# A change to a kernel

A Trainium2 kernel in raw Bass. Each change is traced through the code before it is run; then its result is given, and at the end why.

## The inputs

From the reference program:

~~~python
D_MODEL = 2048
BATCH = 1
SEQ = 256
DEPTH = 1
CHUNK = 64
Q_BLOCK = 2 * CHUNK
MIX_WIDTH = D_MODEL
ATTN_WIDTH = MIX_WIDTH // 2
ATTN_HEADS = 8
ATTN_HEAD_DIM = ATTN_WIDTH // ATTN_HEADS
LRU_WIDTH = MIX_WIDTH - ATTN_WIDTH
LRU_BLOCKS = 8
LRU_BLOCK_DIM = LRU_WIDTH // LRU_BLOCKS
CONV_WIDTH = 4
LRU_C = 8.0
OFF_Q = 0
OFF_K = OFF_Q + ATTN_WIDTH
OFF_V = OFF_K + ATTN_WIDTH
OFF_F = OFF_V + ATTN_WIDTH
OFF_LX = OFF_F + ATTN_HEADS
OFF_LY = OFF_LX + LRU_WIDTH
IN_COLS = OFF_LY + LRU_WIDTH
PEER_HEADS = 8
PEER_N_KEYS = 128
PEER_N_EXPERTS = PEER_N_KEYS * PEER_N_KEYS
PEER_QUERY_DIM = 256
PEER_HALF = PEER_QUERY_DIM // 2
PEER_TOPK = 16
PEER_TOKEN_BLOCK = 128
N_ADA = 6
EPS = 1e-6
DEPTH_2 = 2
N_A = DEPTH_2 // 2
N_B = DEPTH_2 - N_A
SSM_WIDTH = D_MODEL
SSM_GROUP = 16
SSM_GROUPS = SSM_WIDTH // SSM_GROUP
SSM_STATE = 64
N_HEADS = 16
N_KV = 4
HPG = N_HEADS // N_KV
HEAD_DIM = D_MODEL // N_HEADS
ATT_WIDTH = N_HEADS * HEAD_DIM
N_BRANCH = 3
CMP_LEN = 32
CMP_STRIDE = 16
def setup_inputs(seed=0):
    out = dict(first_inputs(seed))
    for name, value in second_inputs(seed + 1).items():
        if name != "x":
            out[name + "_2"] = value
    return out
def setup_inputs(seed=0):
    import zlib
    import numpy as np
    out = dict(_drawn_inputs(seed))
    spreads = {}
    factors = {'conv_b': 3.9,
     'lru_b_a': 8.0,
     'lru_b_x': 8.0,
     'g_attn_out': 2.811,
     'norm_g_2': 8.0,
     'mod_b_2': 8.0,
     'ssm_lam_re_2': 8.0,
     'ssm_b_re_2': 2.834,
     'ssm_b_im_2': 2.784,
     'ssm_c_re_2': 2.868,
     'ssm_c_im_2': 2.815,
     'ssm_b_glu_2': 8.0,
     'kv_norm_g_2': 8.0,
     'kv_mod_b_2': 8.0,
     'cmp_pe_2': 23.472,
     'cmp_b1_2': 39.889,
     'cmp_b2_2': 64.0,
     'final_norm_g_2': 8.179}
    for name, (base, spread) in spreads.items():
        noise = np.random.default_rng([zlib.crc32(name.encode()), seed]).standard_normal(out[name].shape)
        drawn = base * np.exp(spread * noise) if base else spread * noise
        out[name] = __import__('jax').numpy.asarray(drawn.astype(out[name].dtype))
    for name, factor in factors.items():
        out[name] = (out[name] * factor).astype(out[name].dtype)
    return out
~~~

## The kernel

This version passes the check below. Parts that the changes do not touch are left out, as marked.

~~~python
import concourse.bass as bass
from concourse import mybir
from contextlib import ExitStack
import numpy as np
F32 = mybir.dt.float32
F32R = mybir.dt.float32r
BF16 = mybir.dt.bfloat16
U32 = mybir.dt.uint32
I32 = mybir.dt.int32
ALU = mybir.AluOpType
ACT = mybir.ActivationFunctionType
AX = mybir.AxisListType.X
P = 128
T = 256
D = 2048
KT = D // P
R = 4
HEADS = 8
SCALE = float(P) ** -0.5
EPS = 1e-6
NEG = -1e30
LOW = -3.0e38
LRU_C = 8.0
TOPK = 16
SLOTS = HEADS * TOPK
NQ = 4
QW = P // NQ
KV = 4
HPG = 4
NCMP = (T - 32) // 16 + 1
CMP_L = 32
PAIRS = 64
MAGIC = 12582912.0
TWO_PI = 6.283185
HALF_PI = 1.5707963
STAGES = dict(shift_scale=(4, 8, 0, 2), heads=(8, HEADS, 5, 3), w_out=(20, 2, 8, 12), topk=(20, 2, 12, 0),
              tail=(8, 1, 8, 0), hots=(4, 4, 4, 0), early=(16, 4, 8, 7), peer=(24, 12, 16, 8), ssm=(4, 8, 4, 0), glu=(20, 1, 16, 4), ssm_out=(8, 2, 8, 0), kv=(8, 3, 8, 0),
              nsa=(16, KV, 16, 0), w_o=(8, 2, 8, 0))
STREAM = [(name, b * n) for name, (b, n, _, _) in STAGES.items()]
CHUNK0, GEMM0, VEC0 = {}, {}, {}
_c = _g = _v = 0
for _name, (_b, _n, _gb, _vb) in STAGES.items():
    CHUNK0[_name], GEMM0[_name], VEC0[_name] = _c, _g, _v
    _c, _g, _v = _c + _b * _n, _g + _gb * _n, _v + _vb * _n
def use_of(stage, i, pos):
    return CHUNK0[stage] // R + (STAGES[stage][0] // R) * i + pos // R
VEC = [("b_ada", 96), ("b_mod2", 128), ("g_mix", 16), ("g_ffn", 16),
       ("g_final", 16), ("g_merge", 16), ("g_l0", 16), ("g_l1", 16), ("g_kv", 16), ("g_final2", 16),
       ("conv_w", 32), ("conv_b", 8), ("lru_b_a", 8), ("lru_b_x", 8), ("lru_lambda", 8), ("ssm_d", 16),
       ("b_glu", 16), ("cmp_b1", 2), ("cmp_b2", 2), ("cmp_pe", 64), ("lam_re", 64), ("lam_im", 64)]
VOFF = {}
for _name, _n in VEC:
    VOFF[_name] = sum(n for m, n in VEC if m in VOFF)
NVEC = sum(n for _, n in VEC)
def build(nc, a):
    ctx = ExitStack()
    with ctx:
        def sb(name, shape, dt=F32):
            return ctx.enter_context(nc.sbuf_tensor(name, shape, dt))
        def sem(name):
            return ctx.enter_context(nc.semaphore(name))
        ring = sb("ring", [P, R, KT, P])
        x = sb("x", [P, KT, T])
        H = sb("H", [P, KT, T])
        G = sb("G", [P, 8, T])
        early_g = sb("early_g", [P, 4, T])
        vec = sb("vec", [P, NVEC])
        mod_ab = sb("mod_ab", [P, 2, 224])
        mod = mod_ab[:, 0]
        sums = sb("sums", [P, R, 2])
        gain = sb("gain", [P, 5, KT])
        cond = sb("cond", [P, D])
        cst = sb("cst", [P, 2])
        ident = sb("ident", [P, P])
        ones = sb("ones", [P, T])
        iota_t = sb("iota_t", [P, T])
        cmp_neg = sb("cmp_neg", [P, 2, NCMP])
        cmp_one = sb("cmp_one", [P, 2, NCMP])
        in16 = sb("in16", [P, 8])
        par16 = sb("par16", [P, 2])
        in64 = sb("in64", [P, 2])
        neg64 = sb("neg64", [P, 2])
        ident16 = sb("ident16", [P, P], BF16)
        causal16 = sb("causal16", [P, P], BF16)
        iota16b = sb("iota16b", [P, P], BF16)
        var = sb("var", [P, 2, T])
        sd = sb("sd", [P, 2, T])
        rstd = sb("rstd", [P, 2, T])
        NA = 18800
        arena = sb("arena", [P, NA])
        banks = [ctx.enter_context(nc.psum_tensor(f"bank{i}", [P, 512], F32)) for i in range(4)]
        WA = ctx.enter_context(nc.psum_tensor("work_a", [P, 512], F32))
        WB = ctx.enter_context(nc.psum_tensor("work_b", [P, 512], F32))
        WC = ctx.enter_context(nc.psum_tensor("work_c", [P, 512], F32))
        def V(name, n=None):
            o = VOFF[name]
            return vec[:, o:o + (n or dict(VEC)[name])]
        class Region:
            def __init__(self, at=0):
                self.at = at
            def __call__(self, *shape, parts=P, dt=None):
                n = int(np.prod(shape))
                v = arena[0:parts, self.at:self.at + n]
                self.at += n
                assert self.at <= NA, self.at
                if dt is not None:
                    v = v.bitcast(dt)
                if len(shape) == 1:
                    return v
                names = "abcdef"[:len(shape)]
                return v.rearrange(f"p ({' '.join(names)}) -> p {' '.join(names)}",
                                   **{k: s for k, s in zip(names[1:], shape[1:])})
        r = Region()
        M = r(KT, T)
        Qh, Kh, VTh = r(T), r(T), r(T)
        LX = r(T + 4)
        LY = r(T)
        Vr = r(2, P)
        Pr = r(3, P)
        PT = r(3, P)
        xc, rg, ig, ut, at_, t1, t2, gx = [r(T) for _ in range(8)]
        gate_w = r(2, P)
        w_f = Region(18568)(KT, 8)
        rowmax, rowsum, rowrec = r(2), r(2), r(2)
        sp8, lam_t = r(2, 8), r(3, 8)
        fl = r(6, T, parts=8)
        cm = r(2, T, parts=8)
        SQ = Region(14472)(KT, T)
        itmp = Region(14472)(T, dt=I32)
        b_f = sb("b_f", [8, 1])
        r = Region()
        cols = r(2, T)
        parts = arena[:, 2 * T:7 * T // 2].bitcast(BF16).rearrange("p (a b) -> p a b", a=3)
        r.at = 7 * T // 2
        weight = var[:, 0]
        eqB = [var[:, 0, P * k:P * k + P].bitcast(BF16).rearrange("p (b c) -> p b c", c=QW) for k in range(2)]
        Wd = r(2, QW, T)
        GL = rstd
        hotA = [h.bitcast(BF16).rearrange("p (b c) -> p b c", b=8)
                for h in (arena[:, r.at:r.at + 512], sd[:].rearrange("p a b -> p (a b)"))]
        r.at += 512
        hotB = arena[:, r.at:r.at + 768].bitcast(BF16).rearrange("p (a b k c) -> p a b k c", a=2, b=8, k=3)
        r.at += 768
        assert r.at <= NA
        r = Region(5 * T)
        k12 = r(2, HEADS, P)
        Qp = r(2, T)
        S4 = r(4, P)
        v1f, v2f = r(TOPK), r(TOPK)
        i1u, i2u = r(TOPK, dt=U32), r(TOPK, dt=U32)
        i1f, i2f = r(TOPK), r(TOPK)
        cand = r(TOPK, TOPK)
        vs = r(TOPK)
        ic, ich, icl = r(TOPK, dt=U32), r(TOPK, dt=U32), r(TOPK, dt=U32)
        chf, clf = r(TOPK), r(TOPK)
        hot1, hot2 = r(TOPK, TOPK), r(TOPK, TOPK)
        picked = r(3, 2, HEADS, TOPK)
        pmax, psum_, prec = r(2, HEADS), r(2, HEADS), r(2, HEADS)
        r = Region()
        Y = r(KT, T)
        SZ = r(KT, T)
        BB = r(2, KT, 64)
        theta = r(PAIRS + 4)
        mag = r(PAIRS)
        disc = arena[:, 2 * KT * T:r.at]
        CC = r(2, PAIRS, 16)
        ssm_at = r.at
        Bst = r(2, 2, 2, 64)
        Cst = r(2, 2, 4, 2, 16)
        Us = r(2, T)
        tab = cond[:].rearrange("p (a b c d) -> p a b c d", a=2, b=2, c=2)
        ph, rn, Wr = sd, rstd, var
        P1, P2 = r(2, T), r(2, T)
        Z = r(2, 2, T)
        Q1, Q2 = r(2, T), r(2, T)
        X = r(2, 2, T)
        glt = P1
        r = Region()
        bl = r(2, KT, 64)
        bst_ = r(KT)
        br_ = r(2, KT, 64)
        pst = r(PAIRS)
        pe_ = [r(PAIRS) for _ in range(3)]
        e = [r(KT, 64) for _ in range(3)]
        assert r.at <= 2 * KT * T
        r = Region(ssm_at - 2 * PAIRS * 16)
        e += [r(KT, 64) for _ in range(4)]
        assert r.at <= 14472
        r = Region()
        KVT = r(6 * KV, T)
        VR = r(KV, 2, 2, P)
        VCr = r(KV, P, parts=16)
        KC, VCt = r(KV, NCMP), r(KV, NCMP)
        wg = r(KT, 48)
        GT = r(2, 48)
        nsa_at = r.at
        W1 = r(CMP_L, P)
        W2 = r(2, P)
        GC = r(KV * NCMP)
        b1e = r(2)
        r = Region(nsa_at)
        O = r(KT, T)
        Qg = r(HPG, T)
        Vg = r(2, 2, P)
        VCg = r(P, parts=16)
        Pn = r(2, 3, P)
        Pc = r(2, NCMP)
        PTn = r(2, 3, P)
        PTc = r(2, P, parts=16)
        SZn = cond[:, 0:2 * 3 * T].rearrange("p (a b c) -> p a b c", a=2, b=3)
        ot = r(3, T)
        mx, sm, rc = r(6), r(6), r(6)
        slot_loaded = [sem(f"slot{i}_loaded") for i in range(R)]
        slot_free = [sem(f"slot{i}_free") for i in range(R)]
        bank_free = [sem(f"bank{i}_free") for i in range(4)]
        early_stored = [sem(f"early{i}_stored") for i in range(4)]
        stage_end = sem("stage_end")
        params = sem("params_loaded")
        x_loaded = sem("x_loaded")
        S = {}
        def s(name):
            if name not in S:
                S[name] = sem(name)
            return S[name]
        for name in ("consts_ready cond_ready norm_src prod_ready biased merged_scaled "
                     "disc_e disc_f disc_saved lam_ready cond_loaded disc_loaded w1b_used "
                     "squares_ready sums_ready var_ready sd_ready scaled_ready f_in_psum f_ready "
                     "log1p_ready cum_ready gatew_loaded qk_ready vt_ready cm_ready scores_ready negmax_ready "
                     "exps_ready probs_ready xc_ready gates_in_psum lru_u_ready lru_t_ready lru_sq_ready "
                     "ly_ready lru_done vrows_in_psum vrows_ready pt_in_psum pt_ready attn_in_psum attn_ready "
                     "k_loaded peerq_ready s_in_psum s_ready vs_ready vs_exp picked_ready cols_in_psum hot_ready "
                     "hot_used wd_copied early_gelu gelu_ready g_ready ssm_loaded disc_a disc_b disc_c disc_done "
                     "masks_built u_ready bu_in_psum bu_read phase_ready frac_ready table_ready z_ready q_ready "
                     "y_pair gelu_free glu_free y_read y_gelu sig_ready w1_loaded kv_ready vr_in_psum vr_ready "
                     "b1e_ready cmp_gelu cmp2_in_psum kc_ready vc_in_psum gt_in_psum vg_ready q_ready2 "
                     "sn_in_psum negmax2 exps2 probs2 ptn_in_psum ptn_ready on_in_psum sz_ready combined "
                     "out_ready stored").split():
            s(name)
        block = ctx.enter_context(nc.Block())
        def meet(eng, state):
            eng.drain().then_inc(stage_end, 1)
            state[0] += 4
            eng.wait_ge(stage_end, state[0])
        def norm_groups(g):
            return [(j, 0 if g == 1 or j < 2 else 1) for j in range(4)]
        GRANTED = dict(pe=('gates_in_psum', 's_in_psum', 'on_in_psum'), act=('attn_ready', 'pt_ready', 'lru_u_ready'),
                       dve=('lru_done', 's_ready', 'g_ready', 'combined'))
        NORMS = dict(mix=0, merged=1, ffn=2, final=3, l0=4, l1=5, final2=6)
        def loaded(eng, stage, i, pos):
            eng.wait_ge(slot_loaded[pos % R], 16 * (use_of(stage, i, pos) + 1))
        def product(eng, stage, i, pos):
            eng.wait_ge(slot_free[pos % R], use_of(stage, i, pos) + 1)
        @block.sync
        def _(sp):
            def load(stage, i, pos, src, first=False):
                if not first:
                    sp.wait_ge(slot_free[pos % R], use_of(stage, i, pos))
                sp.dma_start(ring[:, pos % R], src).then_inc(slot_loaded[pos % R], 16)
            def plain(stage, src, at=0):
                body, n = STAGES[stage][0:2]
                with sp.Fori(0, n) as i:
                    for pos in range(body):
                        load(stage, i, pos, src[at + body * i + pos])
            sp.dma_start(x[:], a["x"]).then_inc(x_loaded, 16)
            for pos in range(4):
                load("shift_scale", 0, pos, a["w_ada"][pos], first=True)
            with sp.Fori(1, 8) as i:
                for pos in range(4):
                    load("shift_scale", i, pos, a["w_ada"][4 * i + pos])
            sp.wait_ge(stage_end, 4)
            with sp.Fori(0, HEADS) as i:
                load("heads", i, 0, a["w_in"][5 * i])
                sp.wait_ge(s("gates_in_psum"), i + 1)
                sp.dma_start(gate_w, a["gate_w"][i]).then_inc(s("gatew_loaded"), 16)
                for pos in range(1, 5):
                    load("heads", i, pos, a["w_in"][5 * i + pos])
                for pos in range(3):
                    load("heads", i, 5 + pos, a["w_ada"][32 + 3 * i + pos])
            with sp.Fori(0, 2) as i:
                for m in range(4):
                    for k, pos in enumerate((0, 1, 2, 3, 4)):
                        src = a["w_out"][8 * i + 2 * m + k // 2] if k in (0, 2) else \
                            a["w_ada"][56 + 12 * i + 3 * m + (0, 0, 0, 1, 2)[k]]
                        load("w_out", i, 5 * m + pos, src)
            with sp.Fori(0, 2) as i:
                for h in range(4):
                    for k in range(2):
                        load("topk", i, 5 * h + k, a["w_q"][8 * i + 2 * h + k])
                    for k in range(2):
                        load("topk", i, 5 * h + 2 + k, a["w_ada"][80 + 8 * i + 2 * h + k])
                    load("topk", i, 5 * h + 4, a["peer_u"][4 * i + h])
            for pos in range(8):
                load("tail", 0, pos, a["peer_u"][8 + pos])
            with sp.Fori(0, 4) as i:
                for pos in range(4):
                    load("hots", i, pos, a["peer_u"][16 + 4 * i + pos])
            for g in range(4):
                for pos in ((1, 2, 3, 0) if g == 0 else (0, 1, 2, 3)) + tuple(range(4, 16)):
                    if pos == 0:
                        for b in range(4):
                            sp.wait_ge(early_stored[b], 16 + 16 * 8)
                    src = a["early_u"][g] if pos == 0 else \
                        a["peer_v"][8 * g + pos // 2] if pos % 2 else a["w_mod2"][7 * g + pos // 2 - 1]
                    load("early", g, pos, src)
            with sp.Fori(0, 12) as g:
                for half, name in enumerate(("peer_u", "peer_v")):
                    for m in range(4):
# ... lines 308 to 324 left out
        def _(pe):
# ... lines 326 to 328 left out
            def gemm(stage, i, pos, out, bank, need=None, rhs=H, halves=(0, 1)):
                if need is not None:
                    pe.wait_ge(bank_free[bank], need + 1)
                if 0 in halves:
                    loaded(pe, stage, i, pos)
                for half in halves:
                    for k in range(8 * half, 8 * half + 8):
                        last = mm(out, ring[:, pos % R, k, :], rhs[:, k, :], start=(k == 0), stop=(k == KT - 1))
                if 1 in halves:
                    last.then_inc(slot_free[pos % R], 1)
            def gemm_v(stage, i, g, n_, pos, bank, need):
                pe.wait_ge(bank_free[bank], need + 1)
                loaded(pe, stage, i, pos)
                columns = ring[:, pos % R].rearrange("p k n -> p (k n)").rearrange("p (k n) -> p k n", k=8)
                for dd in range(2):
                    out = banks[bank][:, T * dd:T * dd + T]
                    for k in range(8):
                        if n_ == 0 and dd == 0:
                            pe.wait_ge(s("g_ready"), 8 * g + k + 2)
                        last = mm(out, columns[:, k, P * dd:P * dd + P], G[:, k, :], start=(k == 0), stop=(k == 7))
                last.then_inc(slot_free[pos % R], 1)
            def norm_sums(name, groups=1):
                n = NORMS[name]
                for j, g in norm_groups(groups):
                    pe.wait_ge(s("squares_ready"), 4 * n + j + 1)
                    for k in range(4):
                        t = 4 * j + k
                        last = mm(WA[:, g * T:(g + 1) * T], ones[:, 0:P], SQ[:, t, :],
                                  start=(t % (KT // groups) == 0), stop=(t % (KT // groups) == KT // groups - 1))
                last.then_inc(s("sums_ready"), 1)
            def plain(stage, rhs=H):
                body, n = STAGES[stage][0:2]
                with pe.Fori(0, n) as i:
                    for g in range(body):
                        gemm(stage, i, g, banks[g % 4][:, 0:T], g % 4, uses[g % 4] + body // 4 * i + g // 4, rhs)
                for b in range(4):
                    uses[b] += body * n // 4
# ... lines 366 to 446 left out
            def tail(pos):
                gemm("tail", 0, pos, banks[pos % 4][:, 0:T], pos % 4, uses[pos % 4] + pos // 4)
# ... lines 449 to 462 left out
            def spread_unit(unit, bank):
                pe.wait_ge(s("wd_copied"), unit + 1)
                for h in range(2):
                    pe.wait_ge(s("hot_ready"), 2 * unit + h + 1)
                    for j in range(8):
                        o = QW * (8 * h + j)
                        for k in range(3):
                            last = mm(bank[:, o:o + QW], hotA[h][:, j, :], hotB[:, h, j, k, :],
                                      start=(k == 0), stop=(k == 2))
                    last.then_inc(s("hot_used"), 1)
# ... lines 473 to 502 left out
            meet(pe, met)
            pe.sem_inc(s("bu_read"), 2)
            def u_half(i, t, half):
                b = 2 * t % 4
                gemm("ssm", i, 2 * t, banks[b][:, 0:T], b, uses[b] + i + t // 2 if half == 0 else None, halves=(half,))
            def z_half(i, t, half):
                b = (2 * t + 1) % 4
                gemm("ssm", i, 2 * t + 1, banks[b][:, 0:T], b, uses[b] + i + t // 2 if half == 0 else None, halves=(half,))
            def b_times_u(i, t, j):
                tile = 2 * i + t
                if j == 0:
                    pe.wait_ge(s("u_ready"), tile + 1)
                    pe.wait_ge(s("masks_built"), tile + 1)
                pe.wait_ge(s("bu_read"), 4 * tile + j + 1)
                for ri in range(2):
                    done = mm((WA, WB)[j % 2][:, T * ri:T * ri + T],
                              Bst[32 * j:32 * j + 32, t % 2, ri].rearrange("p a b -> p (a b)"),
                              Us[32 * j:32 * j + 32, t % 2, :], start=True, stop=True, tile_position=(32 * j, 0))
                done.then_inc(s("bu_in_psum"), 1)
            def c_times_x(i, t, j):
                tile = 2 * i + t
                if j == 0:
                    pe.wait_ge(s("y_read"), tile + 2)
                pe.wait_ge(s("q_ready"), 4 + 4 * tile + j + 1)
                for ri in range(2):
                    done = mm(WC[32 * j:32 * j + 32, 0:T], Cst[:, t % 2, ri, j].rearrange("p a b -> p (a b)"),
                              X[:, j % 2, ri, :], start=(ri == 0), stop=(ri == 1), tile_position=(0, 32 * j))
                done.then_inc(s("y_pair"), 1)
            def ssm_tile(i, t, last=False):
# ... lines 532 to 609 left out
                def z_half(z, half):
                    c = 4 + z
                    gemm("nsa", g, c, banks[c % 4][:, 0:T], c % 4, uses[c % 4] + 4 * g + c // 4 if half == 0 else None,
                         halves=(half,))
# ... lines 614 to 661 left out
        def _(act):
            A = nc.scalar.activation
            met = [0]
            def vec_sum(i, pos, n, col, half):
                act.wait_ge(s("prod_ready"), 2 * (8 * i + n) + half + 1)
                w = ring[:, pos % R, 8 * half:8 * half + 8, :].rearrange("p k n -> p (k n)")
                A(w, w, ACT.Copy, accum_out=mod_ab[:, half, bass.ds(col, 1)])
                if half == 1:
                    act.drain().then_inc(slot_free[pos % R], 1)
            def norm_squares(name, src):
                n = NORMS[name]
                act.wait_ge(s("norm_src"), n + 1)
                for j in range(4):
                    A(SQ[:, 4 * j:4 * j + 4, :], src[:, 4 * j:4 * j + 4, :], ACT.Square).then_inc(s("squares_ready"), 1)
            def norm_sqrt(name):
                n = NORMS[name]
                act.wait_ge(s("var_ready"), n + 1)
                A(sd[:], var[:], ACT.Sqrt).then_inc(s("sd_ready"), 1)
            def norm_bias(call, bias):
                for k in range(KT):
                    act.wait_ge(s("scaled_ready"), KT * call + k + 1)
                    A(H[:, k, :], SQ[:, k, :], ACT.Identity, bias=bias[:, k:k + 1]).then_inc(s("biased"), 1)
# ... lines 684 to 779 left out
            def early_hidden(stage, i, pos, n, buf, use, bank):
                product(act, stage, i, pos)
                act.wait_ge(early_stored[buf], 16 * (use + 1))
                A(early_g[:, buf, :], banks[bank][:, 0:T], ACT.Gelu_apprx_tanh).then_inc(bank_free[bank], 1)
                act.drain().then_inc(s("early_gelu"), 1)
                act.wait_ge(s("early_gelu"), n + 1)
                act.dma_start(a["early_n"][n], early_g[:, buf, :]).then_inc(early_stored[buf], 16)
# ... lines 787 to 812 left out
            def copy_unit(unit, bank, buf, tok):
                act.wait_ge(s("hot_used"), 2 * unit + 4)
                A(Wd[:, buf, :, bass.ds(tok, 16)],
                  bank[:].rearrange("p (t i) -> p i t", i=QW), ACT.Copy).then_inc(s("wd_copied"), 1)
# ... lines 817 to 829 left out
                    def hidden(n):
                        product(act, "peer", i, 3 * (n // 2) + n % 2)
                        act.wait_ge(s("gelu_free"), 8 * i + n + 1)
                        A(GL[:, n % 2, :], banks[n % 4][:, 0:T], ACT.Gelu_apprx_tanh).then_inc(bank_free[n % 4], 1)
                        act.drain().then_inc(s("gelu_ready"), 1)
# ... lines 835 to 852 left out
            def table(duo, col, n, free):
                for k in range(2):
                    A(ph[:, k, :], iota_t[:], ACT.Copy, scale=theta[:, bass.ds(col + k, 1)])
                act.drain()
                A(rn[:], ph[:], ACT.Copy, bias=MAGIC)
                act.drain()
                A(rn[:], rn[:], ACT.Copy, bias=-MAGIC).then_inc(s("phase_ready"), 1)
                act.wait_ge(s("frac_ready"), n + 1)
                if free is not None:
                    act.wait_ge(s("q_ready"), free)
                A(tab[:, duo, 1], ph[:], ACT.Sin, scale=TWO_PI)
                A(rn[:], ph[:], ACT.Abs)
                act.drain()
                A(tab[:, duo, 0], rn[:], ACT.Sin, scale=-TWO_PI, bias=cst[:, 1:2])
                act.drain().then_inc(s("table_ready"), 1)
            def u_out(i, t):
                product(act, "ssm", i, 2 * t)
                act.wait_ge(s("y_read"), 2 * i + t + 1)
                A(Us[:, t % 2, :], banks[2 * t % 4][:, 0:T], ACT.Copy).then_inc(bank_free[2 * t % 4], 1)
                act.drain().then_inc(s("u_ready"), 1)
            def ssm_tile(i, t, last=False):
                tile = 2 * i + t
                product(act, "ssm", i, 2 * t + 1)
                b = (2 * t + 1) % 4
                A(SZ[:, bass.ds(tile, 1), :], banks[b][:, 0:T], ACT.Silu).then_inc(bank_free[b], 1)
                if not last:
                    table(0, 4 * tile + 4, 2 * tile + 2, 4 + 4 * tile + 2)
                    u_out(i, t + 1)
                    table(1, 4 * tile + 6, 2 * tile + 3, 4 + 4 * tile + 4)
# ... lines 882 to 895 left out
            for g in range(16):
                product(act, "glu", 0, 5 * (g // 4) + g % 4)
                act.wait_ge(s("glu_free"), g + 1)
                A(glt[:, g % 2, :], banks[g % 4][:, 0:T], ACT.Sigmoid,
                  bias=V("b_glu")[:, g:g + 1]).then_inc(bank_free[g % 4], 1)
                act.drain().then_inc(s("sig_ready"), 1)
# ... lines 902 to 933 left out
                def q_out(hh):
                    product(act, "nsa", g, hh)
                    A(Qg[:, hh, :], banks[hh][:, 0:T], ACT.Copy, scale=SCALE).then_inc(bank_free[hh], 1)
                    act.drain().then_inc(s("q_ready2"), 1)
                def z_silu(hh, br):
                    c = 4 + 3 * hh + br
                    product(act, "nsa", g, c)
                    A(SZn[:, hh % 2, br, :], banks[c % 4][:, 0:T], ACT.Silu).then_inc(bank_free[c % 4], 1)
                    act.drain().then_inc(s("sz_ready"), 1)
# ... lines 943 to 971 left out
        def _(dve):
            v = nc.vector
            met = [0]
            def vec_sum(stage, i, pos, col, half):
                if half == 0:
                    loaded(dve, stage, i, pos)
                w = ring[:, pos % R, 8 * half:8 * half + 8, :].rearrange("p k n -> p (k n)")
                v.tensor_tensor_reduce(w, w, cond[:, D // 2 * half:D // 2 * half + D // 2], 1.0, 0.0, ALU.mult, ALU.add,
                                       accum_out=sums[:, pos % R, half:half + 1])
                if half == 1:
                    dve.drain().then_inc(slot_free[pos % R], 1)
                    v.tensor_copy(mod_ab[:, :, bass.ds(col, 1)], sums[:, pos % R, :].unsqueeze(2))
            def whole_vec(stage, i, pos, col):
                for half in range(2):
                    vec_sum(stage, i, pos, col, half)
            def norm_rstd(name, width):
                n = NORMS[name]
                groups = 2 if name == "merged" else 1
                dve.wait_ge(s("sums_ready"), n + 1)
                v.tensor_scalar(var[:, 0:groups], WA[:, 0:groups * T].rearrange("p (a b) -> p a b", b=T),
                                1.0 / width, EPS, ALU.mult, ALU.add)
                if groups == 1:
                    v.tensor_scalar(var[:, 1], WA[:, 0:T], 1.0 / width, EPS, ALU.mult, ALU.add)
                dve.drain().then_inc(s("var_ready"), 1)
                dve.wait_ge(s("sd_ready"), n + 1)
                v.reciprocal(rstd[:], sd[:])
                dve.drain()
            def norm_scale(dst, src, g, signal=None):
                for k in range(KT):
                    ins = v.scalar_tensor_tensor(dst[:, k, :], src[:, k, :], g[:, k:k + 1], rstd[:, k // 8, :],
                                                 ALU.mult, ALU.mult)
                    if signal:
                        ins.then_inc(s(signal), 1)
                dve.drain()
            def modulated_gain(n, g, scale):
                v.tensor_scalar(gain[:, n, :], scale, 1.0, None, ALU.add)
                dve.drain()
                v.tensor_tensor(gain[:, n, :], gain[:, n, :], g, ALU.mult)
                dve.drain()
            def take_mod(lo, hi):
                dve.drain()
                v.tensor_tensor(mod[:, lo:hi], mod[:, lo:hi], mod_ab[:, 1, lo:hi], ALU.add)
                dve.drain()
                v.tensor_tensor(mod[:, lo:hi], mod[:, lo:hi],
                                vec[:, VOFF["b_ada"] + lo:VOFF["b_ada"] + hi], ALU.add)
                dve.drain()
            def residual(stage, i, g, pos, gate):
                product(dve, stage, i, pos)
                m = 8 * i + g
                v.scalar_tensor_tensor(x[:, bass.ds(m, 1), :], banks[g % 4][:, 0:T], gate[:, bass.ds(m, 1)],
                                       x[:, bass.ds(m, 1), :], ALU.mult, ALU.add).then_inc(bank_free[g % 4], 1)
            def plain_residual(stage, gate):
                with dve.Fori(0, 2) as i:
                    for g in range(8):
                        residual(stage, i, g, g, gate)
# ... lines 1027 to 1055 left out
            dve.drain()
            v.tensor_tensor(fl[:, 4, :], fl[:, 4, :], fl[:, 3, :], ALU.subtract)
            dve.drain()
            v.tensor_tensor_scan(fl[:, 5, :], ones[0:8, :], fl[:, 4, :], 0.0, ALU.mult, ALU.add)
# ... lines 1060 to 1123 left out
            def top16(vals, idx, src):
                v.max(vals[:, 0:8], src)
                dve.drain()
                v.max_index(idx[:, 0:8], vals[:, 0:8], src)
                dve.drain()
                v.match_replace(src, vals[:, 0:8], src, LOW)
                dve.drain()
                v.max(vals[:, 8:16], src)
                dve.drain()
                v.max_index(idx[:, 8:16], vals[:, 8:16], src)
# ... lines 1134 to 1158 left out
                    for cf, hot, idx in ((chf, hot1, i1f), (clf, hot2, i2f)):
                        v.tensor_tensor(hot, hot, idx.unsqueeze(1).broadcast_to([P, TOPK, TOPK]), ALU.mult)
                    dve.drain()
                    for w, hot in enumerate((hot1, hot2)):
                        v.tensor_reduce(picked[:, w, tt, bass.ds(i, 1), :].rearrange("p a b -> p (a b)"), hot, AX, ALU.add)
                    v.tensor_copy(picked[:, 2, tt, bass.ds(i, 1), :].rearrange("p a b -> p (a b)"), vs)
                    dve.drain()
            v.tensor_copy(pmax, picked[:, 2, :, :, 0])
            dve.drain()
            for tt in range(2):
                v.tensor_tensor(picked[:, 2, tt], picked[:, 2, tt],
                                pmax[:, tt].unsqueeze(2).broadcast_to([P, HEADS, TOPK]), ALU.subtract)
            dve.drain().then_inc(s("vs_ready"), 1)
            dve.wait_ge(s("vs_exp"), 1)
            v.tensor_reduce(psum_, picked[:, 2], AX, ALU.add)
            dve.drain()
            v.reciprocal(prec, psum_)
            dve.drain()
            for tt in range(2):
                v.tensor_tensor(picked[:, 2, tt], picked[:, 2, tt],
                                prec[:, tt].unsqueeze(2).broadcast_to([P, HEADS, TOPK]), ALU.mult)
            dve.drain().then_inc(s("picked_ready"), 1)
            meet(dve, met)
            take_mod(80, 96)
            dve.wait_ge(s("cond_ready"), 2)
            whole = var[:, 1]
            for k in range(3):
                v.tensor_copy(parts[:, k, :], weight)
                dve.drain()
                if k < 2:
                    v.tensor_copy(whole, parts[:, k, :])
                    dve.drain()
                    v.tensor_tensor(weight, weight, whole, ALU.subtract)
                    dve.drain()
            def first_hots(unit, h, tok):
                dve.wait_ge(s("hot_used"), 2 * unit + h + 1)
                v.tensor_tensor(hotA[h], iota_t[:, 0:P].unsqueeze(1).broadcast_to([P, 8, P]),
                                cols[:, 0, bass.ds(tok, 8)].unsqueeze(2).broadcast_to([P, 8, P]), ALU.is_equal)
                v.tensor_tensor(eqB[h], iota_t[:, 0:QW].unsqueeze(1).broadcast_to([P, 8, QW]),
                                cols[:, 1, bass.ds(tok, 8)].unsqueeze(2).broadcast_to([P, 8, QW]), ALU.is_equal)
                dve.drain()
            def second_hots(unit, h, tok):
                v.tensor_tensor(hotB[:, h], eqB[h].unsqueeze(2).broadcast_to([P, 8, 3, QW]),
                                parts[:, :, bass.ds(tok, 8)].rearrange("p k t -> p t k").unsqueeze(3)
                                .broadcast_to([P, 8, 3, QW]), ALU.mult)
                dve.drain().then_inc(s("hot_ready"), 1)
            with dve.Fori(0, 4) as i:
                for u in range(4):
                    for h in range(2):
                        first_hots(4 * i + u, h, 64 * i + 16 * u + 8 * h)
                        second_hots(4 * i + u, h, 64 * i + 16 * u + 8 * h)
            def next_columns(quarter):
                dve.wait_ge(s("wd_copied"), 2 + 16 * (quarter + 1))
                v.tensor_scalar(cols[:, 1, :], cols[:, 1, :], float(QW), None, ALU.subtract)
                dve.drain()
            def result(stage, i, n, pos):
                product(dve, stage, i, pos)
                for dd in range(2):
                    m = 2 * n + dd
                    last = v.scalar_tensor_tensor(x[:, m, :], banks[n % 4][:, T * dd:T * dd + T],
                                                  mod[:, 80 + m:81 + m], x[:, m, :], ALU.mult, ALU.add)
                last.then_inc(bank_free[n % 4], 1)
            next_columns(0)
            with dve.Fori(0, 4) as g:
                loaded(dve, "early", g, 0)
                hidden = ring[:, 0].rearrange("p k n -> p (k n)").rearrange("p (k n) -> p k n", k=8)
                for n in range(8):
                    v.tensor_tensor(G[:, n, :], hidden[:, n, :], Wd[:, 0, bass.ds(8 * g + n, 1), :], ALU.mult)\
                        .then_inc(s("g_ready"), 1)
                dve.drain().then_inc(slot_free[0], 1)
                for n in range(8):
                    first_hots(4 * g + 16 + n // 2, n % 2, 64 * g + 8 * n)
                    second_hots(4 * g + 16 + n // 2, n % 2, 64 * g + 8 * n)
                    if n > 0:
                        result("early", g, n - 1, 2 * n - 1)
                    if n < 7:
                        whole_vec("early", g, 2 + 2 * n, 96 + 7 * g + n)
                result("early", g, 7, 15)
            for quarter in range(1, NQ):
                par = quarter % 2
                next_columns(quarter)
                with dve.Fori(0, 4) as q:
                    g = 4 * quarter + q
                    i = 4 * (quarter - 1) + q
                    def weigh(n):
                        b = GL[:, n % 2, :]
                        dve.wait_ge(s("gelu_ready"), 8 * i + n + 1)
                        v.tensor_tensor(G[:, n, :], b, Wd[:, par, bass.ds(8 * q + n, 1), :], ALU.mult)\
                            .then_inc(s("g_ready"), 1)
                        dve.drain().then_inc(s("gelu_free"), 1)
                    for c in range(16):
                        if quarter < NQ - 1 and c % 4 < 2:
                            u = 2 * (c // 4) + c % 4
                            first_hots(4 * g + 16 + u // 2, u % 2, 64 * q + 8 * u)
                            second_hots(4 * g + 16 + u // 2, u % 2, 64 * q + 8 * u)
                        if 1 <= c <= 8:
                            weigh(c - 1)
                        if c > 8:
                            result("peer", i, c - 9, 12 + 3 * ((c - 9) // 2) + (c - 9) % 2)
                        if c % 2 == 1:
                            whole_vec("peer", i, 3 * (c // 2) + 2, 124 + 8 * i + c // 2)
                    result("peer", i, 7, 22)
            meet(dve, met)
            take_mod(96, 220)
            norm_rstd("final", D)
            norm_scale(x, x, V("g_final"))
            dve.drain().then_inc(s("norm_src"), 1)
            modulated_gain(2, V("g_l0"), mod[:, 112:128])
            norm_rstd("l0", D)
            norm_scale(SQ, x, gain[:, 2, :], "scaled_ready")
            meet(dve, met)
            def fraction(n):
                dve.wait_ge(s("phase_ready"), n + 1)
                v.tensor_tensor(ph[:], ph[:], rn[:], ALU.subtract)
                dve.drain().then_inc(s("frac_ready"), 1)
            def y_out(i, t):
                tile = 2 * i + t
                dve.wait_ge(s("y_pair"), 4 * tile + 9)
                v.scalar_tensor_tensor(Y[:, bass.ds(tile, 1), :], Us[:, t % 2, :], V("ssm_d")[:, bass.ds(tile, 1)],
                                       WC[:, 0:T], ALU.mult, ALU.add)
                dve.drain().then_inc(s("y_read"), 1)
            def ssm_tile(i, t, first=False, last=False):
                tile = 2 * i + t
                for j in range(4):
                    duo, k = j // 2, j % 2
                    bu = (WA, WB)[j % 2][:].rearrange("p (a b) -> p a b", a=2)
                    dve.wait_ge(s("table_ready"), 2 * tile + duo + 1)
                    dve.wait_ge(s("bu_in_psum"), 4 * tile + j + 1)
                    v.tensor_tensor(P1, bu, tab[:, duo, 0, k:k + 1, :].broadcast_to([P, 2, T]), ALU.mult)
                    v.tensor_tensor(P2, bu, tab[:, duo, 1, k:k + 1, :].broadcast_to([P, 2, T]), ALU.mult)
                    dve.drain().then_inc(s("bu_read"), 1)
                    v.tensor_tensor(Wr[:, 0, :], P1[:, 0, :], P2[:, 1, :], ALU.add)
                    v.tensor_tensor(Wr[:, 1, :], P1[:, 1, :], P2[:, 0, :], ALU.subtract)
                    dve.drain()
                    dve.wait_ge(s("q_ready"), 4 + 4 * tile + j - 1)
                    m = mag[:, bass.ds(4 * tile + j, 1)].broadcast_to([P, T])
                    for ri in range(2):
                        v.tensor_tensor_scan(Z[:, j % 2, ri, :], m, Wr[:, ri, :], 0.0, ALU.mult, ALU.add)
                    dve.drain().then_inc(s("z_ready"), 1)
                    if j == 0 and not first:
                        y_out(i, t - 1)
                    if j == 2 and not last:
                        fraction(2 * tile + 2)
                if not last:
                    fraction(2 * tile + 3)
            fraction(0)
            fraction(1)
            ssm_tile(0, 0, first=True)
            with dve.Fori(0, 7) as i:
                for t in (1, 2):
                    ssm_tile(i, t)
            ssm_tile(7, 1, last=True)
            y_out(7, 1)
            dve.sem_inc(s("glu_free"), 2)
            for g in range(16):
                dve.wait_ge(s("sig_ready"), g + 1)
                v.tensor_tensor(P2[:, g % 2, :], glt[:, g % 2, :], Y[:, g, :], ALU.mult)
                dve.drain().then_inc(s("glu_free"), 1)
                v.tensor_tensor(SZ[:, g, :], P2[:, g % 2, :], SZ[:, g, :], ALU.mult)
                if g == 3:
                    dve.wait_ge(s("cond_ready"), 3)
                if g % 4 == 3:
                    whole_vec("glu", 0, 5 * (g // 4) + 4, 220 + g // 4)
            dve.drain().then_inc(s("merged_scaled"), 1)
            plain_residual("ssm_out", mod[:, 128:144])
            meet(dve, met)
            take_mod(220, 224)
            modulated_gain(3, V("g_kv"), mod[:, 208:224])
            modulated_gain(4, V("g_l1"), mod[:, 160:176])
            norm_rstd("l1", D)
            norm_scale(SQ, x, gain[:, 3, :], "scaled_ready")
            dve.wait_ge(s("w1b_used"), 2)
            v.tensor_tensor(b1e, WC[:, 128:130], V("cmp_b1"), ALU.add).then_inc(s("b1e_ready"), 1)
            norm_scale(SQ, x, gain[:, 4, :], "scaled_ready")
            meet(dve, met)
            gates = GT.rearrange("p t (b n) -> p t b n", b=3)
            with dve.Fori(0, KV) as g:
                for hh in range(HPG):
                    n = 4 * g + hh
                    dve.wait_ge(s("sn_in_psum"), n + 1)
                    for br in range(2):
                        w = (WA, WB)[br]
                        v.tensor_reduce(mx[:, 2 * br:2 * br + 1], w[:, 0:P], AX, ALU.max)
                        v.tensor_reduce(mx[:, 2 * br + 1:2 * br + 2], w[:, P:3 * P], AX, ALU.max)
                    v.tensor_reduce(mx[:, 4:6], WC[:, 0:32].rearrange("p (a b) -> p a b", a=2)[:, :, 0:NCMP], AX, ALU.max)
                    dve.drain()
                    v.tensor_scalar(mx, mx, -1.0, None, ALU.mult).then_inc(s("negmax2"), 1)
                    dve.wait_ge(s("exps2"), n + 1)
                    v.reciprocal(rc, sm)
                    dve.drain()
                    for k, br in enumerate((1, 2, 0)):
                        v.tensor_tensor(rc[:, 2 * k:2 * k + 2], rc[:, 2 * k:2 * k + 2],
                                        gates[:, :, br, bass.ds(n, 1)].rearrange("p a b -> p (a b)"), ALU.mult)
                    dve.drain()
                    for br in range(2):
                        v.tensor_scalar(Pn[:, br, 0, :], Pn[:, br, 0, :], rc[:, 2 * br:2 * br + 1], None, ALU.mult)
                        v.tensor_scalar(Pn[:, br, 1:3, :], Pn[:, br, 1:3, :], rc[:, 2 * br + 1:2 * br + 2], None, ALU.mult)
                    for qt in range(2):
                        v.scalar_tensor_tensor(Pc[:, qt, :], Pc[:, qt, :], rc[:, 4 + qt:5 + qt], cmp_one[:, qt, :],
                                               ALU.mult, ALU.mult)
                    dve.drain().then_inc(s("probs2"), 1)
                    dve.wait_ge(s("sz_ready"), 3 * n + 3)
                    dve.wait_ge(s("on_in_psum"), n + 2)
                    v.tensor_tensor(ot[:, 0, :], WA[:, 0:T], SZn[:, hh % 2, 1, :], ALU.mult)
                    v.tensor_tensor(ot[:, 1, :], WB[:, 0:T], SZn[:, hh % 2, 2, :], ALU.mult)
                    v.tensor_tensor(ot[:, 2, :], WC[:, 0:T], SZn[:, hh % 2, 0, :], ALU.mult)
                    dve.drain().then_inc(s("combined"), 1)
                    v.tensor_tensor(ot[:, 0, :], ot[:, 0, :], ot[:, 1, :], ALU.add)
                    dve.drain()
                    v.tensor_tensor(O[:, bass.ds(n, 1), :], ot[:, 0, :], ot[:, 2, :], ALU.add)
                    dve.drain()
            meet(dve, met)
            plain_residual("w_o", mod[:, 176:192])
            meet(dve, met)
            norm_rstd("final2", D)
            norm_scale(SQ, x, V("g_final2"))
            dve.drain().then_inc(s("out_ready"), 1)
        @block.gpsimd
        def _(pool):
            gp = nc.gpsimd
            met = [0]
            gp.memset(ones[:], 1.0)
            gp.iota(itmp, [[1, T]], base=0, channel_multiplier=0)
            pool.drain()
            gp.tensor_copy(iota_t[:], itmp)
            gp.tensor_copy(iota16b[:], itmp[:, 0:P])
            def select(out, src, base, pattern, cm_, op, fill):
                pool.drain()
                gp.affine_select(out=out, in_=src, compare_op=op, fill=fill, base=base, pattern=pattern,
                                 channel_multiplier=cm_)
            select(ident[:], ones[:, 0:P], 0, [[-1, P]], 1, ALU.is_equal, 0.0)
            gp.memset(causal16[:], 0.0)
            select(causal16[:], causal16[:], 0, [[-1, P]], 1, ALU.is_ge, NEG)
            gp.tensor_copy(ident16[:], ident[:])
            gp.memset(cmp_neg[:], 0.0)
            select(cmp_neg[:], cmp_neg[:], -31, [[P, 2], [-16, NCMP]], 1, ALU.is_ge, NEG)
            gp.memset(cmp_one[:], 1.0)
            select(cmp_one[:], cmp_one[:], -31, [[P, 2], [-16, NCMP]], 1, ALU.is_ge, 0.0)
            select(in16[:], ones[:, 0:8], 0, [[-16, 8]], 1, ALU.is_ge, 0.0)
            select(in16[:], in16[:], 15, [[16, 8]], -1, ALU.is_ge, 0.0)
            select(in64[:], ones[:, 0:2], 0, [[-64, 2]], 1, ALU.is_ge, 0.0)
            select(in64[:], in64[:], 63, [[64, 2]], -1, ALU.is_ge, 0.0)
            pool.drain()
            i16 = in16[:].rearrange("p (a b) -> p b a", b=2)
            gp.tensor_tensor(par16[:], i16[:, :, 0], i16[:, :, 1], ALU.add)
            gp.tensor_scalar(neg64[:], in64[:], -1.0, None, ALU.mult)
            for k in (2, 3):
                pool.drain()
                gp.tensor_tensor(par16[:], par16[:], i16[:, :, k], ALU.add)
            pool.drain().then_inc(s("consts_ready"), 1)
            def tt(out, a_, b_, op):
                gp.tensor_tensor(out, a_, b_, op)
            pool.wait_ge(s("disc_a"), 1)
            lr, li = bl[:, 0], bl[:, 1]
            dt = bst_.unsqueeze(2).broadcast_to([P, KT, 64])
            tt(e[0], lr, dt, ALU.mult)
            tt(e[1], li, dt, ALU.mult)
            tt(pe_[0], V("lam_re"), pst, ALU.mult)
            tt(pe_[1], V("lam_im"), pst, ALU.mult)
            tt(e[4], lr, lr, ALU.mult)
            tt(e[5], li, li, ALU.mult)
            pool.drain()
            tt(e[4], e[4], e[5], ALU.add)
            pool.drain().then_inc(s("disc_e"), 1)
            for ang, tmp in ((e[1], e[2]), (pe_[1], pe_[2])):
                gp.tensor_scalar(ang, ang, 1.0 / (2 * np.pi), None, ALU.mult)
                pool.drain()
                gp.tensor_scalar(tmp, ang, MAGIC, None, ALU.add)
                pool.drain()
                gp.tensor_scalar(tmp, tmp, MAGIC, None, ALU.subtract)
                pool.drain()
                tt(ang, ang, tmp, ALU.subtract)
                pool.drain()
            gp.tensor_copy(theta[:, 0:PAIRS], pe_[1])
# ... lines 1433 to 1437 left out
            pool.drain()
            gp.tensor_scalar(e[2], e[2], 1.0, None, ALU.subtract)
            pool.drain()
            tt(e[0], e[2], lr, ALU.mult)
# ... lines 1442 to 1445 left out
            tt(e[0], e[0], e[1], ALU.add)
            tt(e[5], e[5], e[6], ALU.subtract)
            pool.wait_ge(s("disc_f"), 1)
            pool.drain()
# ... lines 1450 to 1456 left out
            pool.drain()
            tt(BB[:, 0], BB[:, 0], e[1], ALU.subtract)
            tt(BB[:, 1], BB[:, 1], e[2], ALU.add)
            pool.drain().then_inc(s("disc_done"), 1)
# ... lines 1461 to 1463 left out
            def vec_times(i, pos, half):
                if half == 0:
                    loaded(pool, "topk", i, pos)
                w = ring[:, pos % R, 8 * half:8 * half + 8, :].rearrange("p k n -> p (k n)")
                gp.tensor_tensor(w, w, cond[:, D // 2 * half:D // 2 * half + D // 2], ALU.mult)\
                    .then_inc(s("prod_ready"), 1)
# ... lines 1470 to 1481 left out
            def masks(i, t):
                tile = 2 * i + t
                pool.wait_ge(s("y_pair"), 4 * tile + 1)
                for ri in range(2):
                    gp.tensor_tensor(Bst[:, t % 2, ri], BB[:, ri, bass.ds(tile, 1), :].broadcast_to([P, 2, 64]),
                                     par16[:].unsqueeze(2).broadcast_to([P, 2, 64]), ALU.mult)
                for ri in range(2):
                    gp.tensor_tensor(Cst[:, t % 2, ri],
                                     CC[:, ri, bass.ds(4 * tile, 4), :].unsqueeze(2).broadcast_to([P, 4, 2, 16]),
                                     (in64, neg64)[ri][:].unsqueeze(1).unsqueeze(3).broadcast_to([P, 4, 2, 16]),
                                     ALU.mult)
                pool.drain().then_inc(s("masks_built"), 1)
            def ssm_tile(i, t, last=False):
                tile = 2 * i + t
                for j in range(4):
# ... lines 1497 to 1501 left out
                    pool.wait_ge(s("y_pair"), 4 * tile + j + 4)
                    gp.tensor_tensor(X[:, j % 2, 0, :], Q1[:, 0, :], Q2[:, 1, :], ALU.subtract)
                    gp.tensor_tensor(X[:, j % 2, 1, :], Q2[:, 0, :], Q1[:, 1, :], ALU.add)
                    pool.drain().then_inc(s("q_ready"), 1)
# ... lines 1506 to 1522 left out
def _tiles(w):
    return np.ascontiguousarray(w.reshape(KT, P, w.shape[1] // P, P).transpose(2, 1, 0, 3))
def _turned(w):
    return np.ascontiguousarray(w.T).reshape(w.shape[1] // P, P, KT, P)
def _cols(v):
    return v.reshape(-1, P).T
def kernel(**inputs):
# ... lines 1530 to 1581 left out
    for name, value in arrays.items():
        feed["in_" + name] = np.ascontiguousarray(value)
        aps[name] = nc.dram_tensor("in_" + name, value.shape, mybir.dt.from_np(value.dtype), kind="ExternalInput").ap()
    aps["disc"] = nc.dram_tensor("discretised", (P, 2 * KT * 64 + 2 * PAIRS + 4), F32, kind="Internal").ap()
    early = nc.dram_tensor("early_hidden", (P, 32, T), F32, kind="Internal").ap()
    aps["early_n"] = early.rearrange("p n t -> n p t")
    aps["early_u"] = early.rearrange("p (g k) t -> g p (k t)", k=8).rearrange("g p (k n) -> g p k n", n=P)
    aps["out"] = nc.dram_tensor("out_0", (P, KT, T), F32, kind="ExternalOutput").ap()
# ... lines 1590 to 1593 left out
~~~

## The check

Each version is built for the chip and then run in the instruction-level simulator with its race detector on. The run must end, and the outputs must be finite and agree with the reference within bounds. A version can fail by a data race, a semaphore race, a deadlock, NaN or inf, wrong values, a read of memory that it has not written, or a refusal by the build. The simulator fills memory that was never written with NaN and refuses most reads of bytes that still belong to an earlier tile. The race detector takes semaphore waits and drains, with what follows from them, as order. Queue order serves between TensorE's matmuls and transposes, except in the row-tile case below; on another engine it does not order a compute instruction's write after an earlier compute instruction's read, whatever the distance. It also counts as data races, when nothing orders them, two engines on one PSUM bank and 32-partition quadrant, reads included; two matmuls from different row tiles of one tiling mode into one bank and quadrant; and two Pool instructions in which different Q7 cores both read or both write the same 16 partitions, the cores being counted from each operand's start partition. A wait on an engine's compute instruction covers its earlier compute instructions. Most reads of SBUF or PSUM bytes last written under another tensor's name are refused, padding included.

## Change 1, to the kernel above

~~~diff
--- before.py
+++ after.py
@@ -92,6 +92,7 @@
         WA = ctx.enter_context(nc.psum_tensor("work_a", [P, 512], F32))
         WB = ctx.enter_context(nc.psum_tensor("work_b", [P, 512], F32))
         WC = ctx.enter_context(nc.psum_tensor("work_c", [P, 512], F32))
+        WD = ctx.enter_context(nc.psum_tensor("work_d", [P, 512], F32))
         def V(name, n=None):
             o = VOFF[name]
             return vec[:, o:o + (n or dict(VEC)[name])]
@@ -169,12 +170,12 @@
         Cst = r(2, 2, 4, 2, 16)
         Us = r(2, T)
         tab = cond[:].rearrange("p (a b c d) -> p a b c d", a=2, b=2, c=2)
-        ph, rn, Wr = sd, rstd, var
-        P1, P2 = r(2, T), r(2, T)
+        ph, rn = sd, rstd
+        P1 = WD[:].rearrange("p (a b) -> p a b", a=2)
+        glt, P2 = r(2, T), r(2, T)
         Z = r(2, 2, T)
         Q1, Q2 = r(2, T), r(2, T)
         X = r(2, 2, T)
-        glt = P1
         r = Region()
         bl = r(2, KT, 64)
         bst_ = r(KT)
@@ -1286,14 +1287,15 @@
                     dve.wait_ge(s("bu_in_psum"), 4 * tile + j + 1)
                     v.tensor_tensor(P1, bu, tab[:, duo, 0, k:k + 1, :].broadcast_to([P, 2, T]), ALU.mult)
                     v.tensor_tensor(P2, bu, tab[:, duo, 1, k:k + 1, :].broadcast_to([P, 2, T]), ALU.mult)
-                    dve.drain().then_inc(s("bu_read"), 1)
-                    v.tensor_tensor(Wr[:, 0, :], P1[:, 0, :], P2[:, 1, :], ALU.add)
-                    v.tensor_tensor(Wr[:, 1, :], P1[:, 1, :], P2[:, 0, :], ALU.subtract)
+                    dve.drain()
+                    v.tensor_tensor(bu[:, 0, :], P1[:, 0, :], P2[:, 1, :], ALU.add)
+                    v.tensor_tensor(bu[:, 1, :], P1[:, 1, :], P2[:, 0, :], ALU.subtract)
                     dve.drain()
                     dve.wait_ge(s("q_ready"), 4 + 4 * tile + j - 1)
                     m = mag[:, bass.ds(4 * tile + j, 1)].broadcast_to([P, T])
                     for ri in range(2):
-                        v.tensor_tensor_scan(Z[:, j % 2, ri, :], m, Wr[:, ri, :], 0.0, ALU.mult, ALU.add)
+                        last = v.tensor_tensor_scan(Z[:, j % 2, ri, :], m, bu[:, ri, :], 0.0, ALU.mult, ALU.add)
+                    last.then_inc(s("bu_read"), 1)
                     dve.drain().then_inc(s("z_ready"), 1)
                     if j == 0 and not first:
                         y_out(i, t - 1)
~~~

### Trace

**Step 1. The hunks in order.**
- Hunk 1 adds `WD`, a PSUM tensor `work_d` of [P, 512] F32.
- Hunk 2 drops `Wr` (it was `var`), makes `P1` a [P, 2, 256] view of `WD`, and gives `glt` its own `r(2, T)` where `P1` stood. `P2` keeps its place, and the old `glt = P1` goes.
- Hunk 3, in the vector `ssm_tile`: the drain after the two products no longer increments `bu_read`. The sums go into `bu` (`WA` or `WB`) instead of `Wr`. The scans read `bu`, their result is bound to the name `last`, and `last.then_inc(s("bu_read"), 1)` replaces the old increment.

**Step 2. PSUM space.** The tensors are `bank0..3`, `work_a`, `work_b`, `work_c` and now `work_d`. Each has 512 x 4 = 2048 bytes per partition, so the total is 8 x 2048 = 16384. The Trainium skill's PSUM page gives 8 banks of 2 KiB, 16 KiB per partition. This fits exactly.

**Step 3. Arena layout.** Before, the order after `Us` was P1, P2, Z. Now it is glt, P2, Z with the same 512 + 512 elements. Nothing behind them moves. `glt` is written by `A(glt[:, g % 2, :], ..., ACT.Sigmoid, ...)` before `v.tensor_tensor(P2..., glt[:, g % 2, :], ...)` reads it behind `sig_ready`, and both stay under the name `arena`.

**Step 4. Are the new operands legal?**
- `P1 = bu * tab` has one PSUM input, an SBUF input and an fp32 PSUM output.
- `bu[:, 0, :] = P1[:, 0, :] + P2[:, 1, :]` has one PSUM input (`WD`) and one SBUF input.
- The scan takes `m` from `mag` in SBUF and `bu[:, ri, :]` from PSUM.

The PSUM page limits a Vector instruction to one PSUM tensor input and 4-byte writes. All of these keep to that.

**Step 5. Can the in-place write of `bu` race?** Both products read all of `bu`, then a bare `dve.drain()` stands before `bu` is overwritten. Another drain stands before the scans. `P1` and `P2` of the next j are written after that same drain, which follows their last readers. Each WD element is written by the product before it is read. No pair is left open inside the engine.

**Step 6. Does TensorE return to the bank too soon?** `pe.sem_inc(s("bu_read"), 2)` seeds the count, and `b_times_u` waits for `4 * tile + j + 1`. For pair n that means n - 1 finished pairs, up to n - 2, the last user of the same bank. At n = 2, the wait is 3 = 2 + 1, so pair 0 must have finished. At n = 63, the wait is 64, so 62 pairs, 0 to 61. The increment now sits on the second scan, and a wait on it covers the first scan and the bank's earlier reads and writes. The different row tiles 0 and 64 in `WA` are ordered by the same chain. The bank is protected.

**Step 7. Does the later increment make a cycle by itself?** It now follows `dve.wait_ge(s("q_ready"), 4 + 4 * tile + j - 1)`, so pair n of `b_times_u` depends on Pool pair n - 4, and through `y_pair` on an older `c_times_x`. TensorE's interleaving in its `ssm_tile` is left out (lines 532 on), so this point cannot be finished from print, and nothing printed shows a cycle here.

**Step 8. What is `last`?** The header is `def ssm_tile(i, t, first=False, last=False):`, so `last` is already a parameter. It is used at `if j == 2 and not last: fraction(2 * tile + 2)` and at `if not last: fraction(2 * tile + 3)`. The new line `last = v.tensor_tensor_scan(...)` rebinds it on every j. Does the value remain false for an ordinary tile? At j = 0, after the scans, `last` is the instruction handle, on which `.then_inc` is called. An ordinary Python object of that kind is true, so `not last` is False from then on.

**Step 9. The first trip by hand.** Before the tiles, `fraction(0)` and `fraction(1)` bring `frac_ready` to 2. Then `ssm_tile(0, 0, first=True)` runs with `last=False` on entry.
- j = 0: `last` becomes a handle. `y_out` is skipped because `first` is true.
- j = 2: `not last` is False, so `fraction(2)` is not emitted.
- After the loop: `not last` is False, so `fraction(3)` is not emitted.

The body inside `dve.Fori(0, 7)` also calls `ssm_tile(i, t)` for t = 1 and 2, and loses both its fractions in the same way. The final call had `last=True` and emitted none anyway. The whole phase thus emits two fractions instead of 32.

**Step 10. Who waits for the missing increments?** ScalarE in its `ssm_tile`, tile 0, calls `table(0, 4 * tile + 4, 2 * tile + 2, ...)`, that is n = 2. It increments `phase_ready` and then executes `act.wait_ge(s("frac_ready"), n + 1)`, a wait for 3. The only printed increment of `frac_ready` is the drain in `fraction`, so the count stays at 2. ScalarE never reaches `act.drain().then_inc(s("table_ready"), 1)` for table 2, and `u_out(i, t + 1)` behind it never issues.

VectorE meanwhile finishes tile 0 and enters tile 1: `dve.wait_ge(s("table_ready"), 2 * tile + duo + 1)` is a wait for 3. Tables 0 and 1 give 2. VectorE stops, and TensorE stops too, since `b_times_u` of tile 1 needs `u_ready` from that ScalarE queue. The prologue of the ScalarE phase is partly left out (lines 882 to 895), but its two tables are the ones that `fraction(0)` and `fraction(1)` serve.

**Step 11. Remaining places.** `var` is no longer written in this phase. The printed later reader, `norm_sqrt`, reads it only after `norm_rstd` rewrites both halves. `WA` is next written by the l1 norm sums, after the vector engine's later signals. Neither place adds a fault.

**Step 12. Weighing.** Memory, banks and operand rules hold for the new data path. The one fault is the name `last`: it shadows the parameter and silently drops every `fraction` call inside the tiles. This does not depend on the schedule, and it precedes any output. The forecast is a hang at tile 1 of the state-space phase, with ScalarE waiting for `frac_ready` 3 and VectorE for `table_ready` 3.

Verdict before the run: it deadlocks (chance of passing: 3 in 100).

### Result

The version deadlocked.

~~~text
DeadlockException: Deadlock detected!
simulate(): machine quiescent with 7 timeline(s) still parked — deadlock:
  The program has branches, so an instruction said to be still to come may never run.
  Core 0: ACT is stuck at I-7111 (EventSemaphore, just before kernel.py:864): frac_ready (Sem186) is 2 and must be >= 3. Everything found on this core that adds to it has run; DVE I-10514 (Drain, just before kernel.py:1288) is the last in program order.
  Core 0: PE is stuck at I-4134 (EventSemaphore, just before kernel.py:519): u_ready (Sem182) is 1 and must be >= 2. ACT I-7120 (Drain, just before kernel.py:856) would add 1, but comes 8 instructions after I-7111, where ACT is stuck; 2 more instructions would add to it.
  Core 0: DVE is stuck at I-12608 (FusedRegOps, just before kernel.py:1288): table_ready (Sem187) is 2 and must be >= 3. ACT I-7116 (Drain, just before kernel.py:872) would add 1, but comes 5 instructions after I-7111, where ACT is stuck; 5 more instructions would add to it.
  Core 0: SP is stuck at I-12130 (FusedRegOps, just before kernel.py:259): slot3_free (Sem107) is 138 and must be >= 139. PE I-4182 (Matmult, kernel.py:337) would add 1, but comes 29 instructions after I-4134, where PE is stuck; 16 more instructions would add to it.
  Core 0: PL is stuck at I-11796 (TensorTensor, kernel.py:1501): z_ready (Sem188) is 4 and must be >= 5. DVE I-10599 (Drain, just before kernel.py:1278) would add 1, but comes 11 instructions after I-12608, where DVE is stuck; 11 more instructions would add to it.
~~~

## Trying a fix

Steps 8 to 10 found this fault: binding `last` to the scan drops `fraction`. ACT's `frac_ready` is 2 and needs 3; DVE's `table_ready` is 2 and needs 3. The handle needs a name other than the parameter's. No other printed place shows this slip.

~~~diff
--- before.py
+++ after.py
@@ -1295,6 +1295,6 @@
                     m = mag[:, bass.ds(4 * tile + j, 1)].broadcast_to([P, T])
                     for ri in range(2):
-                        last = v.tensor_tensor_scan(Z[:, j % 2, ri, :], m, bu[:, ri, :], 0.0, ALU.mult, ALU.add)
-                    last.then_inc(s("bu_read"), 1)
+                        scan = v.tensor_tensor_scan(Z[:, j % 2, ri, :], m, bu[:, ri, :], 0.0, ALU.mult, ALU.add)
+                    scan.then_inc(s("bu_read"), 1)
                     dve.drain().then_inc(s("z_ready"), 1)
                     if j == 0 and not first:
~~~

With `last` left as the parameter, every tile but the final one emits its two fractions, 32 in all with the first two. The later `bu_read` adds little: its pair n - 2 waits for Pool pair n - 4, while the in-order vector queue already waited for pair n - 5. One pair tighter is unlikely to close a cycle, though the left-out TensorE order keeps some risk. PSUM is full at eight banks but fits, and the bank accesses remain ordered. Chance of passing: 90 in 100.

The patched version passed the check.

The pass confirms that the rename gives the tiles their `fraction` calls back, and that the later `bu_read` closes no cycle in the left-out TensorE order, which the forecast left open. It does not show a chip's behaviour, since the patched version was not run on one. The patch cures the fault, adds no order and gives up no part of the change; no other printed place needs mending.

## Why change 1 failed

The deciding rule is Python's: an assignment inside a function rebinds the parameter of that name. Both tests of `not last` then see the instruction handle, and the increments of `frac_ready` that ScalarE waits for are never built. Before the change the loop bound no instruction to a name: `dve.drain().then_inc(s("bu_read"), 1)` chained the call. A chip would hang too (not run), since the program lacks the increments; the Trainium skill's page on debugging hangs lists unsatisfiable semaphore waits as a cause.

The trace in hindsight. Steps 8 to 10 decided it, and the message bears them out. Recounted: 15 tiles that are not last give 30 fractions, 32 with the first two; the eight PSUM tensors fill 16384 bytes; at pair 63 a wait for 64 less the seed of 2 means 62 finished pairs.

Step 7 left a cycle through `q_ready` open because TensorE's order is left out; the patched version keeps that later increment and passes, so the simulator finds no cycle there. The truth of the handle in step 8 was an assumption, which the result bears out.

To carry over. When a change binds an instruction's result to a name inside a helper, check that the name is not a parameter or another local whose old value the helper reads later; then count the increments still emitted against the waits on the other engines.
